# Expert-weight prefetch: a new on-chip area for two first quarters, quarter-granular ring placement with a semaphore per quarter, and a smaller DMA scratch

A Trainium2 kernel in raw Bass, reviewed for correctness before it was run.

## The reference

~~~python
import numpy as np
import jax, jax.numpy as jnp
from jax import lax
D_MODEL = 2048
BATCH = 1
SEQ = 256
DEPTH = 1
CHUNK = 64
D_MIX = D_MODEL
D_A = D_MIX // 2
D_B = D_MIX // 4
D_C = D_MIX - D_A - D_B
CONV_A = 3
GMLP_BLOCK = 128
HEADS_B = 4
HEAD_DIM_B = D_B // HEADS_B
CONV_C = 31
D_IN = 3 * D_A + 2 * D_B + 2 * D_C
N_EXPERTS = 32
N_GROUPS = 8
EXPERTS_PER_GROUP = N_EXPERTS // N_GROUPS
TOP_K = 2
D_EXPERT = D_MODEL // 4
MOE_BLOCK = 256
LN_EPS = 1e-5
DEEPNORM_ALPHA = (2 * DEPTH) ** 0.25
DEEPNORM_BETA = (8 * DEPTH) ** -0.25
kernel_name = "hybrid_conv_gmlp_conformer_grouped_moe_deepnorm"
def layer_norm(x, g, b):
    xf = x.astype(jnp.float32)
    mu = jnp.mean(xf, axis=-1, keepdims=True)
    var = jnp.mean(jnp.square(xf - mu), axis=-1, keepdims=True)
    y = (xf - mu) * lax.rsqrt(var + LN_EPS) * g.astype(jnp.float32) + b.astype(jnp.float32)
    return y.astype(x.dtype)
def causal_dwconv(x, w):
    k, c = w.shape
    return lax.conv_general_dilated(
        x, w[:, None, :].astype(x.dtype), window_strides=(1,), padding=[(k - 1, 0)],
        dimension_numbers=("NWC", "WIO", "NWC"), feature_group_count=c)
def spatial_mask(dtype):
    pos = np.arange(GMLP_BLOCK) // CHUNK
    return jnp.asarray(pos[None, :] <= pos[:, None], dtype=dtype)
def hybrid_mixer(x, w_in, conv_a, gate_ws, gate_bs, ln_v_g, ln_v_b,
                 conv_c, conv_c_b, ln_c_g, ln_c_b, w_out):
    bsz, seq, _ = x.shape
    h = jnp.einsum("bsd,de->bse", x, w_in)
    cuts = [int(c) for c in np.cumsum([D_A, D_A, D_A, D_B, D_B, D_C])]
    b_gate, c_gate, xa, u, v, ca, cg = jnp.split(h, cuts, axis=-1)
    y_a = b_gate * causal_dwconv(c_gate * xa, conv_a)
    vn = layer_norm(v, ln_v_g, ln_v_b)
    vb = vn.reshape(bsz, seq // GMLP_BLOCK, GMLP_BLOCK, HEADS_B, HEAD_DIM_B)
    ws = gate_ws * spatial_mask(gate_ws.dtype)[None]
    z = jnp.einsum("hij,bnjhd->bnihd", ws, vb) + gate_bs.T[None, None, :, :, None]
    y_b = u * z.reshape(bsz, seq, D_B)
    glu = ca * jax.nn.sigmoid(cg)
    y_c = causal_dwconv(glu, conv_c) + conv_c_b
    y_c = jax.nn.silu(layer_norm(y_c, ln_c_g, ln_c_b))
    y = jnp.concatenate([y_a, y_b, y_c], axis=-1)
    return jnp.einsum("bse,ed->bsd", y, w_out)
def grouped_moe(x, w_router, b_router, w1, w3, w2):
    bsz, seq, d = x.shape
    xt = x.reshape(-1, d)
    t = xt.shape[0]
    s = jax.nn.sigmoid(jnp.einsum("td,de->te", xt.astype(jnp.float32),
                                  w_router.astype(jnp.float32)))
    sel = (s + b_router.astype(jnp.float32)).reshape(t, N_GROUPS, EXPERTS_PER_GROUP)
    group_score = lax.top_k(sel, TOP_K)[0].sum(-1)
    g_idx = jnp.argmax(group_score, axis=-1)
    cand = jnp.take_along_axis(sel, g_idx[:, None, None], axis=1)[:, 0]
    _, local = lax.top_k(cand, TOP_K)
    e_idx = g_idx[:, None] * EXPERTS_PER_GROUP + local
    s_sel = jnp.take_along_axis(s, e_idx, axis=1)
    gates = s_sel / jnp.sum(s_sel, axis=-1, keepdims=True)
    m = t * TOP_K
    flat_e = e_idx.reshape(m)
    flat_t = jnp.arange(m, dtype=jnp.int32) // TOP_K
    flat_g = gates.reshape(m)
    order = jnp.argsort(flat_e)
    se = flat_e[order]
    counts = jnp.bincount(flat_e, length=N_EXPERTS)
    padded = (counts + MOE_BLOCK - 1) // MOE_BLOCK * MOE_BLOCK
    pend = jnp.cumsum(padded)
    pstart = pend - padded
    start = jnp.cumsum(counts) - counts
    dest = pstart[se] + jnp.arange(m) - start[se]
    n_blocks = -(-m // MOE_BLOCK) + N_EXPERTS
    p = n_blocks * MOE_BLOCK
    slot_t = jnp.full((p,), t, jnp.int32).at[dest].set(flat_t[order])
    slot_g = jnp.zeros((p,), jnp.float32).at[dest].set(flat_g[order])
    blk_e = jnp.minimum(jnp.searchsorted(pend, jnp.arange(n_blocks) * MOE_BLOCK, side="right"),
                        N_EXPERTS - 1)
    x_pad = jnp.concatenate([xt, jnp.zeros((1, d), xt.dtype)], axis=0)
    def expert_block(args):
        tok, e = args
        xb = x_pad[tok]
        hb = jax.nn.silu(xb @ w1[e]) * (xb @ w3[e])
        return hb @ w2[e]
    y_slots = lax.map(expert_block, (slot_t.reshape(n_blocks, MOE_BLOCK), blk_e))
    y_slots = y_slots.reshape(p, d) * slot_g[:, None].astype(y_slots.dtype)
    y = jax.ops.segment_sum(y_slots, slot_t, num_segments=t + 1)[:t]
    return y.reshape(bsz, seq, d)
def setup_inputs(seed: int = 0) -> dict:
    key = jax.random.key(seed)
    ks = jax.random.split(key, 24)
    L, D, E, F = DEPTH, D_MODEL, N_EXPERTS, D_EXPERT
    nrm = lambda k, shape, scale: jax.random.normal(k, shape, jnp.float32) * scale
    return {
        "x": nrm(ks[0], (BATCH, SEQ, D), 1.0),
        "ln_in_g": 1.0 + nrm(ks[1], (D,), 0.02),
        "ln_in_b": nrm(ks[2], (D,), 0.02),
        "w_in": nrm(ks[3], (L, D, D_IN), D ** -0.5),
        "conv_a": nrm(ks[4], (L, CONV_A, D_A), CONV_A ** -0.5),
        "gate_ws": nrm(ks[5], (L, HEADS_B, GMLP_BLOCK, GMLP_BLOCK), GMLP_BLOCK ** -0.5),
        "gate_bs": 1.0 + nrm(ks[6], (L, HEADS_B, GMLP_BLOCK), 0.1),
        "ln_v_g": 1.0 + nrm(ks[7], (L, D_B), 0.02),
        "ln_v_b": nrm(ks[8], (L, D_B), 0.02),
        "conv_c": nrm(ks[9], (L, CONV_C, D_C), CONV_C ** -0.5),
        "conv_c_b": nrm(ks[10], (L, D_C), 0.02),
        "ln_c_g": 1.0 + nrm(ks[11], (L, D_C), 0.02),
        "ln_c_b": nrm(ks[12], (L, D_C), 0.02),
        "w_out": nrm(ks[13], (L, D_MIX, D), DEEPNORM_BETA * D_MIX ** -0.5),
        "ln1_g": 1.0 + nrm(ks[14], (L, D), 0.02),
        "ln1_b": nrm(ks[15], (L, D), 0.02),
        "w_router": nrm(ks[16], (D, E), D ** -0.5),
        "b_router": nrm(ks[17], (E,), 0.01),
        "w1": nrm(ks[18], (L, E, D, F), D ** -0.5),
        "w3": nrm(ks[19], (L, E, D, F), D ** -0.5),
        "w2": nrm(ks[20], (L, E, F, D), DEEPNORM_BETA * F ** -0.5),
        "ln2_g": 1.0 + nrm(ks[21], (L, D), 0.02),
        "ln2_b": nrm(ks[22], (L, D), 0.02),
    }
def reference(x, ln_in_g, ln_in_b, w_in, conv_a, gate_ws, gate_bs, ln_v_g, ln_v_b,
              conv_c, conv_c_b, ln_c_g, ln_c_b, w_out, ln1_g, ln1_b,
              w_router, b_router, w1, w3, w2, ln2_g, ln2_b):
    h = layer_norm(x, ln_in_g, ln_in_b)
    for l in range(DEPTH):
        mix = hybrid_mixer(h, w_in[l], conv_a[l], gate_ws[l], gate_bs[l], ln_v_g[l], ln_v_b[l],
                           conv_c[l], conv_c_b[l], ln_c_g[l], ln_c_b[l], w_out[l])
        h = layer_norm(DEEPNORM_ALPHA * h + mix, ln1_g[l], ln1_b[l])
        ffn = grouped_moe(h, w_router, b_router, w1[l], w3[l], w2[l])
        h = layer_norm(DEEPNORM_ALPHA * h + ffn, ln2_g[l], ln2_b[l])
    return h
_drawn_inputs = setup_inputs
def setup_inputs(seed=0):
    import zlib
    import numpy as np
    out = dict(_drawn_inputs(seed))
    spreads = {}
    factors = {'ln_v_g': 8.0,
     'ln_v_b': 14.447,
     'conv_c_b': 3.38,
     'ln_c_g': 13.762,
     'ln_c_b': 8.0,
     'ln2_g': 7.641,
     'ln2_b': 7.818}
    for name, (base, spread) in spreads.items():
        noise = np.random.default_rng([zlib.crc32(name.encode()), seed]).standard_normal(out[name].shape)
        drawn = base * np.exp(spread * noise) if base else spread * noise
        out[name] = __import__('jax').numpy.asarray(drawn.astype(out[name].dtype))
    for name, factor in factors.items():
        out[name] = (out[name] * factor).astype(out[name].dtype)
    return out
~~~

## The kernel before

This version passed the check below.

Parts that the change does not touch are left out, as marked.

~~~python
from contextlib import ExitStack
import concourse.bass as bass
from concourse import mybir
P = 128
F32 = mybir.dt.float32
F32R = mybir.dt.float32r
I32 = mybir.dt.int32
ALU = mybir.AluOpType
ACT = mybir.ActivationFunctionType
AX_X = mybir.AxisListType.X
EPS = 1e-5
ALPHA = 2.0 ** 0.25
FAR = 1e30
def hybrid_layer(nc, x, ln_in_g, ln_in_b, w_in, conv_a, gate_ws, gate_bs, ln_v_g, ln_v_b,
                 conv_c, conv_c_b, ln_c_g, ln_c_b, w_out, ln1_g, ln1_b, w_router, b_router,
                 w1, w3, w2, ln2_g, ln2_b, out):
    _, SEQ, D = x.shape
    TT = SEQ // P
    KT = D // P
    TAPS_A, D_A = conv_a.shape[1:]
    TAPS_C, D_C = conv_c.shape[1:]
    HEADS = gate_ws.shape[1]
    BLK = gate_ws.shape[2]
    D_B = ln_v_g.shape[1]
    E = w_router.shape[1]
    FE = w1.shape[3]
    FT = FE // P
    CW = 512
    CT = CW // P
    NG, GE = 8, 4
    CAP = 64
    BLOCKS = SEQ // CAP
    PAIRS = E // 2
    NC = D // CW
    N_IN = w_in.shape[2] // CW
    N_OUT = NC
    N_MIX = N_IN + N_OUT
    STEP_UNITS = 12
    SLOTS = 8
    TWO = 2
    HALF = KT // 2
    SPLIT_FILLS = 32
    COMBINED = (4, 2)
    HELD = (STEP_UNITS - 2, STEP_UNITS - 1)
    LATE_ROWS = 2
    ROW_A = TAPS_C + 3
    ROWS = ROW_A + 2 * TAPS_A
    PAD_A, PAD_C = TAPS_A - 1, TAPS_C - 1
    assert TT == 2 and BLK == P and D_A == 2 * CW and D_B == D_C == CW and HEADS == CT
    assert TWO * STEP_UNITS % SLOTS == 0 and PAIRS % TWO == 0
    UNIT = 4
    UNITS = KT // UNIT
    U_LEN = UNIT * CW
    UNIT_FLOATS = 2 * U_LEN
    assert UNIT_FLOATS == HALF * CW == TT * D
    N_UNITS = N_MIX * UNITS
    SPLITS = 3
    PRODUCTS = ((0, 0), (0, 1), (1, 0))
    GROUPS = KT // 4
    in_order = [t * GROUPS + q for q in range(GROUPS) for t in range(TT)]
    brought = {g: (e, n) for e, groups in enumerate(((0, 1, 4, 2, 3), (5, 6, 7))) for n, g in enumerate(groups)}
    B0, C0, XA0 = 0, D_A, 2 * D_A
    U0 = 3 * D_A
    V0, CA0, CG0 = U0 + D_B, U0 + 2 * D_B, U0 + 2 * D_B + D_C
    in_cols = [CA0, CG0, V0, U0] + [c + h * CW for h in range(2) for c in (C0, XA0, B0)]
    N_FIRST = 4
    assert len(in_cols) == N_IN
    with ExitStack() as ctx:
        def sb(name, shape, dt=F32):
            return ctx.enter_context(nc.sbuf_tensor(name, shape, dt))
        def sem(name):
            return ctx.enter_context(nc.semaphore(name))
        def aligned():
            return (nc.sbuf_base + 31) // 32 * 32
        ring_at = aligned()
        ring = sb("ring", [P, SLOTS - 2, UNIT_FLOATS])
        slot0 = sb("slot0", [P, UNIT_FLOATS])
        area_a = sb("area_a", [P, TT, D])
        area_b = sb("area_b", [P, TT, D])
        c_at = aligned()
        area_c = sb("area_c", [P, KT, SEQ])
        d_at = aligned()
        area_d = sb("area_d", [P, KT, SEQ])
        area_g = sb("area_g", [P, 2, D])
        psum = ctx.enter_context(nc.psum_tensor("psum", [P, 8, CW], F32))
        raw_bytes = 4 * 2 * UNIT_FLOATS
        w_high = [nc.alloc_sbuf_tensor_at(f"w_high{b}", [P, UNIT, CW], F32R, offset=ring_at + raw_bytes + 4 * U_LEN * b)
                  for b in range(SPLITS)]
        w_low = [nc.alloc_sbuf_tensor_at(f"w_low{q}", [P, UNIT, CW], F32R, offset=ring_at + 4 * U_LEN * q)
                 for q in range(UNITS)]
        low_at = ring_at + raw_bytes + 4 * U_LEN * SPLITS
        APART = (c_at - low_at) // (4 * SEQ)
        assert APART * 4 * SEQ == c_at - low_at
        in_both = nc.alloc_sbuf_tensor_at("in_both", [P, APART + KT, SEQ], F32R, offset=low_at)
        in_part = [in_both[:, APART:APART + KT, :], in_both[:, 0:KT, :]]
        assert raw_bytes + 4 * (U_LEN * SPLITS + KT * SEQ) <= 4 * 5 * UNIT_FLOATS
        def raw_unit(u):
            u = u % UNITS
            return ring[:, u // 2, (u % 2) * U_LEN:(u % 2 + 1) * U_LEN].rearrange("p (k c) -> p k c", k=UNIT)
        flat_a = area_a[:].rearrange("p t d -> p (t d)")
        flat_g = area_g[:].rearrange("p t d -> p (t d)")
        def quarter(flat, n):
            return flat[:, n * CT * SEQ:(n + 1) * CT * SEQ]
        plain = quarter(flat_a, 0).rearrange("p (c s) -> p c s", c=CT)
        sigm = quarter(flat_a, 1).rearrange("p (c s) -> p c s", c=CT)
# ... lines 106 to 110 left out
        gate_shift = quarter(flat_g, 3)[:, 0:HEADS * BLK].rearrange("p (h i) -> p h i", h=HEADS)
        at = 0
        smalls = []
        for parts, width in ((CT, PAD_C + SEQ), (CT, PAD_A + SEQ), (1, CW), (CT, ROWS), (HEADS, BLK), (HEADS, BLK),
                             (1, P)):
            smalls.append(slot0[:, at:at + parts * width].rearrange("p (c s) -> p c s", c=parts))
            at += parts * width
        assert at <= UNIT_FLOATS
        glu, gated_x, rows_all, chan, ws_raw, ws_t, ln_all = smalls
        tile_sums = glu
# ... lines 121 to 146 left out
        y_high, y_low = (nc.alloc_sbuf_tensor_at(f"y_{name}", [P, 2, CW], F32R, offset=d_at + 4 * 2 * CW * i)
                         for i, name in enumerate(("high", "low")))
        silu_h, hidden, hidden_2, rt_2 = (flat_d[:, n * CW:(n + 1) * CW] for n in (4, 5, 6, 7))
        hidden_t = hidden_2.rearrange("p (f s) -> p f s", f=FT)
# ... lines 151 to 156 left out
        logit_bias = one_hot[:, 0].rearrange("p t s -> p (t s)")[:, 0:TT * E]
        slots = [slot0[:], flat_g, ring[:, SLOTS - 3, :]] + [ring[:, i, :] for i in range(SLOTS - 3)]
        rows_1 = router_w[0:2 * NC, 0:CW]
        logit_part = c_rstd[:, 0, :]
# ... lines 161 to 164 left out
        LAST_COLS = slice((NC - 1) * CW, NC * CW)
        scaled_row = c_rstd[:].rearrange("p r s -> p (r s)")
        gathered = area_c[:].rearrange("p k s -> p (k s)")[:, 0:KT * P].rearrange("p (k s) -> p k s", k=KT)
        hidden_t_2 = area_c[:].rearrange("p k s -> p (k s)")[:, KT * P:KT * P + CW].rearrange("p (f s) -> p f s", f=FT)
        one_hot_t_2 = nc.alloc_sbuf_tensor_at("one_hot_t_2", [P, TT, P], F32R, offset=c_at + 4 * (KT * P + CW))
        s_brt = sem("router_shift_loaded")
        s_rt, s_g2, s_gain = sem("router_weights_loaded"), sem("ln2_rows_loaded"), sem("gain_loaded")
        s_x = [sem(f"x_loaded{t}") for t in range(TT)]
        s_small, s_ws, s_g, s_vrow, s_out = (
            sem(n) for n in ("rows_loaded", "ws_loaded", "ln_rows_loaded", "v_rows_loaded", "stored"))
        raw_loaded = [sem(f"raw_unit_loaded{i}") for i in range(UNITS)]
        s_ln, ln_turned, ln_chan_ready = sem("ln_rows_loaded_small"), sem("ln_rows_turned"), sem("ln_chan_ready")
        h_cm_ready = [sem(f"h_channel_major_ready{i}") for i in range(2)]
        in_low_pool = sem("in_low_pool_ready")
        loaded = [sem(f"expert_half_loaded{i}") for i in range(SLOTS)]
        second_rows = [sem(f"late_second_quarters_loaded{i}") for i in range(3)]
        held_loaded = [sem(f"held_half_loaded{i}") for i in range(2)]
        loaded_again = [sem(f"expert_half_loaded_again{i}") for i in range(SLOTS)]
        s_wide, s_third, s_tail = ([sem(f"last_{name}_columns_loaded{f}") for f in range(FT)]
                                   for name in ("wide", "third", "fourth"))
        high_ready, low_ready = sem("high_ready"), sem("low_ready")
        in_high, in_low = sem("in_high_ready"), sem("in_low_ready")
        consts = sem("consts_ready")
        units_done = sem("units_done")
        experts_done = sem("expert_units_done")
        drained = [sem(f"psum_drained{i}") for i in range(3)]
        extra_ready, extra_drained = sem("extra_ready"), sem("extra_drained")
# ... lines 192 to 218 left out
            sem(f"last_columns_{name}") for name in ("normed", "turned", "scaled", "turned_back", "out"))
        half_hidden, half_turned, half_kept = sem("last_hidden_half"), sem("last_half_turned"), sem("last_half_kept")
        ht_ready, ht_drained = sem("hidden_t_ready"), sem("hidden_t_drained")
        gt_ready, gt_drained = sem("onehot_t_ready"), sem("onehot_t_drained")
        y_ready, y_drained = sem("y_ready"), sem("y_drained")
        comb_ready, comb_added = sem("combined_ready"), sem("combined_added")
        y_out, first_added = sem("y_out"), sem("last_combined_first_tile_added")
        def slot_of(m):
            assert m not in HELD
            return m % SLOTS if m < HELD[0] else (m - 2) % SLOTS
        LATE = STEP_UNITS * PAIRS - SLOTS - 2
        PRODUCTS_DONE = (STEP_UNITS - 1) * (PAIRS - 2) + 4 * UNITS + FT - 1
        def arrivals(m):
            return 16 * sum(2 if i < SPLIT_FILLS else 1
                            for i in range(m + 1) if i not in HELD and slot_of(i) == slot_of(m))
        SPREAD_BANK = 6
        def quarter_of(m, r):
            if m == HELD[1]:
                return flat_a[:, r * D:(r + 1) * D]
            if m == HELD[0]:
                return (flat_d[:, 0:D], area_c[:].rearrange("p k s -> p (k s)")[:, KT * P:KT * P + D])[r]
            return slots[slot_of(m)][:, r * D:(r + 1) * D]
        def chunk_psum(n):
            assert n not in WIDE
            b = 6 if n == 4 else 2 * (n % 3)
            return psum[:, b:b + 2, :]
        WIDE = {3: 0, 5: 0, 6: 4, 7: 0}
        def wide_psum(n):
            banks = psum[:, WIDE[n]:WIDE[n] + CT, :]
            return banks[:, :, 0:SEQ], banks[:, :, SEQ:2 * SEQ]
        def channel_psum(n):
            return chunk_psum(n).rearrange("p b (c s) -> p (b c) s", s=SEQ)
        def spread(row):
            return row.partition_broadcast(P)
        def group_of(g, t):
            half, r = divmod(g, 2)
            rows_of = area_a[:, t, half * D // 2:(half + 1) * D // 2].rearrange("p (s k) -> p k s", s=P)
            return (area_b[:, t, g * CW:(g + 1) * CW].rearrange("p (k s) -> p k s", k=UNIT),
                    rows_of[:, r * UNIT:(r + 1) * UNIT])
        block = ctx.enter_context(nc.Block())
        @block.sync
        def _(sp):
            for t in range(TT):
                sp.dma_start(area_a[:, t, :], x[0, t * P:(t + 1) * P, :]).then_inc(s_x[t], 16)
                if t == 0:
                    for r, src in enumerate((ln_in_g, ln_in_b)):
                        sp.dma_start(ln_rows[r * KT:(r + 1) * KT, :],
                                     src.rearrange("(k p) -> k p", p=P)).then_inc(s_ln, 16)
            def half_matrix(j, pair):
                part, i = divmod(j, 2)
                return (w1, w3, w2)[part // 2][0, 2 * pair + i].rearrange("(h p r) d -> h p (r d)", h=2, p=P)[part % 2]
            def load_small():
                sp.dma_start(rows[0:TAPS_C, :], conv_c[0]).then_inc(s_small, 16)
                for r, src in enumerate((conv_c_b, ln_c_g, ln_c_b)):
                    sp.dma_start(rows[TAPS_C + r:TAPS_C + r + 1, :], src).then_inc(s_small, 16)
                for h in range(2):
                    sp.dma_start(rows[ROW_A + h * TAPS_A:ROW_A + (h + 1) * TAPS_A, :],
                                 conv_a[0][:, h * CW:(h + 1) * CW]).then_inc(s_small, 16)
                sp.dma_start(ws_raw[:], gate_ws[0].rearrange("h i j -> i h j")).then_inc(s_ws, 16)
                sp.dma_start(b_rt[:], spread(b_router)).then_inc(s_brt, 16)
                sp.dma_start(w_rt, w_router.rearrange("(k p) e -> p k e", p=P)).then_inc(s_rt, 16)
            def load_norm_rows():
                for r, src in enumerate((ln1_g[0], ln1_b[0])):
                    sp.dma_start(gain[:, r, :].rearrange("p (h k) -> p h k", h=2),
                                 src.rearrange("(h p k) -> p h k", h=2, p=P)).then_inc(s_gain, 16)
                sp.wait_ge(w_sums_ready, 1)
                for r, src in enumerate((ln1_g[0], ln1_b[0])):
                    sp.dma_start(rows_1[r * NC:(r + 1) * NC, :],
                                 src.rearrange("(c w) -> c w", w=CW)).then_inc(s_rows, 16)
            def load_quarter(m, r):
                sp.dma_start(quarter_of(m, r), half_matrix(m % STEP_UNITS, m // STEP_UNITS)[:, r * D:(r + 1) * D]).then_inc(
                    held_loaded[HELD.index(m)] if m in HELD else loaded[slot_of(m)], 16)
            ahead = {UNITS * N_IN + 4 + i: at for i, at in enumerate(((2, 0), (2, 1), (7, 1), (0, 0), (0, 1), (1, 0), (1, 1)))}
            for u in range(N_UNITS):
                n, q = divmod(u, UNITS)
                if n < N_IN:
                    src = w_in[0][:, in_cols[n]:in_cols[n] + CW]
                else:
                    src = w_out[0][:, (n - N_IN) * CW:(n - N_IN + 1) * CW]
                if u >= UNITS:
                    sp.wait_ge(units_done, u - UNITS + 1)
                sp.dma_start(raw_unit(u), src.rearrange("(q k p) c -> q p k c", q=UNITS, p=P)[q]).then_inc(
                    raw_loaded[q], 16)
                if u == UNITS * (N_IN + 2) - 1:
                    load_norm_rows()
                    sp.wait_ge(y_b_done, 1)
                    sp.wait_ge(yc_done, CT)
                    sp.wait_ge(drained[0], 4)
                if u in ahead:
                    load_quarter(*ahead[u])
                if u == UNITS - 1:
                    load_small()
                    sp.dma_start(area_g[:, 0, :], spread(ln_in_g)).then_inc(s_g, 16)
                    sp.dma_start(area_g[:, 1, :], spread(ln_in_b)).then_inc(s_g, 16)
                    sp.wait_ge(ln_turned, 1)
                    for r, src in enumerate((ln1_g[0], ln1_b[0])):
                        sp.dma_start(ln_rows[r * KT:(r + 1) * KT, :], src.rearrange("(k p) -> k p", p=P)).then_inc(s_ln, 16)
            def load_expert_unit(m, j, pair):
                sp.dma_start(slots[slot_of(m)], half_matrix(j, pair)).then_inc(loaded[slot_of(m)], 16)
            def load_again(n, j, pair):
                sp.dma_start(slots[n % SLOTS], half_matrix(j, pair)).then_inc(loaded_again[n % SLOTS], 16)
            def last_unit_used(j):
                sp.wait_ge(experts_done, (STEP_UNITS - 1) * (PAIRS - 2) + 2 * UNITS + j // 2 * 2 + 2)
            def unit_used(it, j, r=1):
                if j < STEP_UNITS - 2 or r == 0:
                    sp.wait_ge(experts_done, (STEP_UNITS - 1) * it + j // 2 * 2 + r + 1)
                else:
                    sp.wait_ge(y_ready, NC * it + NC)
            for freed, quarters in ((UNITS - 3, ((3, 0), (HELD[0], 0))), (UNITS - 2, ((3, 1), (6, 0), (6, 1))),
                                    (UNITS - 1, ((4, 0), (5, 0))), (UNITS, ((4, 1), (5, 1), (7, 0), (HELD[0], 1)))):
                sp.wait_ge(units_done, N_UNITS - UNITS + freed)
                for m, r in quarters:
                    if (m, r) == (HELD[0], 0):
                        sp.wait_ge(half_summed, 1)
                    load_quarter(m, r)
            sp.wait_ge(normed, 2 * TT + UNITS // 2 * TT)
            sp.wait_ge(normed_late, 2 * TT)
            for r in range(2):
                load_quarter(HELD[1], r)
            N_HALVES = PAIRS * STEP_UNITS
            refills = [((m, m + 1), m - SLOTS) for m in range(SLOTS, HELD[0], 2)]
            refills += [((m, m + 1), m - HELD[0]) for m in range(STEP_UNITS, SLOTS + STEP_UNITS, 2)]
            refills += [((m, m + 1), m - SLOTS) for m in range(SLOTS + STEP_UNITS, SPLIT_FILLS, 2)]
            for both, held in refills:
                for r in range(2):
                    unit_used(held // STEP_UNITS, held % STEP_UNITS, r)
                    for m in both:
                        load_quarter(m, r)
            sp.wait_ge(logits_ready, 1)
            for r, src in enumerate((ln2_g[0], ln2_b[0])):
                sp.dma_start(last_rows_2[r * CT:(r + 1) * CT, :],
                             src[LAST_COLS].rearrange("(k p) -> k p", p=P)).then_inc(s_last_rows, 16)
            LAST = N_HALVES - 2 * SLOTS
            for m in range(SPLIT_FILLS, LAST):
                unit_used((m - SLOTS) // STEP_UNITS, (m - SLOTS) % STEP_UNITS)
                load_expert_unit(m, m % STEP_UNITS, m // STEP_UNITS)
            for n in range(SLOTS - 2):
                unit_used(PAIRS - 2, n)
                if n < HALF // 2:
                    load_expert_unit(LAST + n, n, PAIRS - 1)
                else:
                    load_expert_unit(LAST + n, n + UNITS, PAIRS - 2)
            def load_pair(m, j, pair):
                for r in range(2):
                    for i in range(2):
                        sp.dma_start(quarter_of(m + i, r), half_matrix(j + i, pair)[:, r * D:(r + 1) * D]).then_inc(
                            loaded[slot_of(m + i)] if r == 0 else second_rows[(m - LATE) // 2], 16)
            unit_used(PAIRS - 2, SLOTS - 2)
            load_pair(LATE, STEP_UNITS - 2, PAIRS - 2)
            for j in range(0, UNITS, 2):
                last_unit_used(j)
                load_pair(LAST + SLOTS + j, UNITS + j, PAIRS - 1)
            def load_columns(m, at, i, f, first, end, signal):
                rows_of = w2[0, E - 2 + i].rearrange("(h p r) d -> h p r d", h=2, p=P)[f // 2][:, f % 2]
                width = (end - first) * CW
                sp.dma_start(slots[slot_of(m)][:, at * width:(at + 1) * width], rows_of[:, first * CW:end * CW]).then_inc(signal, 16)
            last_unit_used(SLOTS - 4)
            for f in range(FT):
                for i in range(2):
                    load_columns(N_HALVES - 4 + i, f, i, f, 0, 2, s_wide[f])
            sp.wait_ge(y_ready, NC * (PAIRS - 1))
            for c, signal in ((2, s_third), (3, s_tail)):
                for f in range(FT):
                    for i in range(2):
                        load_columns(N_HALVES - 4 + c, FT * i + f, i, f, c, c + 1, signal[f])
            def load_ln2_rows():
                for r, src in enumerate((ln2_g[0], ln2_b[0])):
                    sp.dma_start(slot0[:, r * D:(r + 1) * D], spread(src)).then_inc(s_g2, 16)
            sp.wait_ge(flag_ready, 1)
            more = sp.value_load(overflow[0:1, 0:1], min_val=0, max_val=1)
            with sp.If(more > 0):
                sp.wait_ge(y_ready, NC * PAIRS)
                with sp.Fori(1, BLOCKS) as b:
                    with sp.Fori(0, PAIRS // TWO) as i2:
                        for n in range(TWO * STEP_UNITS):
                            s, j = divmod(n + STEP_UNITS - SLOTS, STEP_UNITS)
                            unit_used(PAIRS * b + TWO * i2 + (s - 1), j)
                            load_again(n, n % STEP_UNITS, TWO * i2 + n // STEP_UNITS)
                sp.wait_ge(y_ready, NC * PAIRS * BLOCKS)
                load_ln2_rows()
# ... lines 399 to 438 left out
        CONSTS = 9
        @block.tensor
        def _(pe):
# ... lines 442 to 514 left out
            def tokens(n, after=()):
# ... lines 516 to 519 left out
                for q in range(UNITS):
                    w = unit(UNITS * n + q)
                    if n == N_IN:
                        pe.wait_ge(in_high, TT * KT // 4 + (1 if q == 0 else UNITS))
                        pe.wait_ge(in_low, GROUPS + (1 if q == 0 else UNITS))
                    by_tile = n >= N_IN and q == UNITS - 1
                    order = [(k, t) for k in range(UNIT) for t in range(TT)]
# ... lines 527 to 605 left out
            def fold_part():
                pe.wait_ge(part_kept, 1)
                for t in range(TT):
                    pe.matmul(psum[:, 5, t * E:(t + 1) * E], logit_part[:, t * P:(t + 1) * P], fold[:],
                              start=t == 0, stop=False, skip_group_check=True)
            def logits_rest():
                for t in range(TT):
                    pe.wait_ge(r_kept, TT * (NC - 1) + t + 1)
                    for k in range(KT - CT, KT):
                        mm = pe.matmul(psum[:, 5, t * E:(t + 1) * E], area_d[:, k, t * P:(t + 1) * P],
                                       w_scaled[:, k, :], start=False, stop=k == KT - 1, skip_group_check=True)
                mm.then_inc(logits_ready, 1)
            def spread_rows(c):
# ... lines 619 to 625 left out
                mm.then_inc(rows_spread, 1)
            tokens(N_IN)
            tokens(N_IN + 1, {1: [(turn_sums, 0)]})
            tokens(N_IN + 2, {1: [(turn_sums, 1)], 2: [(logits_part, 0)]})
            tokens(N_IN + 3, {0: [(logits_part, 1)], 1: [(turn_sums, 2)], 2: [(logits_part, 2)]})
            turn_sums(3)
            logits_rest()
# ... lines 633 to 635 left out
            picks = rt[:, 5, :]
            pe.matmul(psum[:, 1, 0:2 * E], before[:], picks, start=True, stop=False, skip_group_check=True)
            pe.matmul(psum[:, 1, 2 * E:3 * E], ones[:], picks[:, 0:E], start=False, stop=False, skip_group_check=True)
            pe.matmul(psum[:, 1, E:3 * E], ones[:], picks, start=False, stop=True,
                      skip_group_check=True).then_inc(ranks_ready, 1)
            def gather(it, b, g):
                for j in range(4):
                    for t in range(TT):
                        mm = pe.matmul(psum[:, 2 + g % 2, j * P:(j + 1) * P],
                                       area_b[:, t, (4 * g + j) * P:(4 * g + j + 1) * P],
                                       one_hot[:, b, t, :], start=t == 0, stop=t == TT - 1)
                mm.then_inc(gather_ready, 1)
            def arrived(m):
                pair = (m // 2 * 2, m // 2 * 2 + 1)
                if m % 2 == 0:
                    for n in pair:
                        if n in HELD:
                            pe.wait_ge(held_loaded[HELD.index(n)], 16 * 2)
                        else:
                            pe.wait_ge(loaded[slot_of(n)], arrivals(n))
                elif LATE <= m < LATE + 6:
                    pe.wait_ge(second_rows[(m - LATE) // 2], 16 * 2)
                return [[quarter_of(n, r) for r in range(2)] for n in pair]
            def arrived_again(i2, n):
                fills = TWO * STEP_UNITS // SLOTS
                pair = (n // 2 * 2, n // 2 * 2 + 1)
                if n % 2 == 0:
                    for one in pair:
                        pe.wait_ge(loaded_again[one % SLOTS], 16 * fills * (i2 - PAIRS // TWO) + 16 * (one // SLOTS + 1))
                return [[slots[one % SLOTS][:, r * D:(r + 1) * D] for r in range(2)] for one in pair]
            def combine(it, c):
                if c == 0:
# ... lines 668 to 671 left out
                for t in range(TT):
                    bank = COMBINED[c % 2] + t
                    pe.matmul(psum[:, bank, :], one_hot_t[:, t, :], y_high[:, c % 2, :], start=True, stop=False)
                    mm = pe.matmul(psum[:, bank, :], one_hot_t[:, t, :], y_low[:, c % 2, :], start=False, stop=True)
                mm.then_inc(comb_ready, 1)
            def combine_apart(it, c):
# ... lines 678 to 680 left out
                pe.wait_ge(comb_added, NC * it + c - 1)
                last = c == NC - 1
                if last:
                    for t in range(TT):
                        pe.matmul(psum[:, 2 + t, :], ident[:], area_a[:, t, LAST_COLS], start=True, stop=False)
                pe.wait_ge(y_drained, NC * it + c + 1)
                for t in range(TT):
                    bank = 2 * (c % 2) + t
                    pe.matmul(psum[:, bank, :], one_hot_t_2[:, t, :], y_high[:, c % 2, :], start=not last, stop=False)
                    mm = pe.matmul(psum[:, bank, :], one_hot_t_2[:, t, :], y_low[:, c % 2, :], start=False, stop=True)
                    if last and t == 0:
                        mm.then_inc(tile0_combined, 1)
                mm.then_inc(comb_ready, 1)
            def slot_gates(it, b):
# ... lines 695 to 699 left out
                mm.then_inc(slot_gates_ready, 1)
            def unit_products(it, s, halves_of, behind, first=False, row=None, units=range(2 * UNITS)):
                for j in units:
                    if j < UNITS:
# ... lines 704 to 726 left out
            def turn_hidden(it, s):
# ... lines 728 to 733 left out
                mm.then_inc(gt_ready, 1)
            def turn_between(it, s, first=False):
                pe.wait_ge(onehot_ready, it + 2)
                if not first:
# ... lines 738 to 742 left out
            def hidden_rows(f, halves):
# ... lines 744 to 751 left out
                if f < FT - 1:
                    mm.then_inc(experts_done, 1)
            def step(it, first=False):
                s = it % TWO
                row = it - LATE_ROWS if LATE_ROWS <= it < LATE_ROWS + NC else None
# ... lines 757 to 762 left out
            def step_again(i2, s):
# ... lines 764 to 770 left out
                for c in range(NC):
                    combine(it, c)
            def last_rows(f, c, halves, signal):
                pe.wait_ge(signal[f], 16 * 2)
                for i in range(2):
                    mm = pe.matmul(psum[i * CAP:(i + 1) * CAP, 4 + c, :], hidden_t_2[:, f, i * CAP:(i + 1) * CAP],
# ... lines 777 to 851 left out
            with pe.Else():
                pe.nop()
            def turn_columns(src, bank, signal):
                for j in range(CT):
                    mm = pe.transpose(psum[:, bank, j * P:(j + 1) * P], src[:, j * P:(j + 1) * P], ident[:])
                mm.then_inc(signal, 1)
            for t in range(TT):
                pe.wait_ge(last_normed, t + 1)
# ... lines 860 to 864 left out
        def _(act):
# ... lines 866 to 894 left out
            def input_high(g):
# ... lines 896 to 898 left out
                at = slice(k, k + 4), slice(t * P, (t + 1) * P)
                act.activation(in_part[0][:, at[0], at[1]], area_d[:, at[0], at[1]], ACT.Copy).then_inc(in_high, 1)
            root(1, slice(0, 1))
            normalise_tile(0)
# ... lines 903 to 953 left out
            def output_high(q):
                act.wait_ge(units_done, UNITS * (N_IN - 1) + q + 1)
                if q == 0:
                    act.wait_ge(drained[0], 3)
# ... lines 958 to 1012 left out
            def keep_gathered(it, groups):
                for g in groups:
# ... lines 1015 to 1018 left out
                    ins.then_inc(gather_drained, 1)
            def keep_y_high(it, c, close=False):
                act.wait_ge(y_ready, NC * it + c + 1)
                if c >= 2 or close:
# ... lines 1023 to 1035 left out
            def step(it, behind):
# ... lines 1037 to 1041 left out
                if behind:
                    keep_y_high(it - 1, 2)
                    keep_y_high(it - 1, 3)
                act.wait_ge(experts_done, (STEP_UNITS - 1) * it + UNITS)
                act.activation(silu_h, psum[:, 0, :], ACT.Silu).then_inc(silu_ready, 1)
                keep_gathered(it + 1, (0,))
                keep_turned(it, hidden_t, one_hot_t)
                keep_gathered(it + 1, (1,))
            def last_step():
                it = PAIRS - 1
                keep_slot_gates(it)
                keep_gathered(it, (2, 3))
                act.wait_ge(experts_done, (STEP_UNITS - 1) * (it - 1) + 3 * UNITS)
                act.activation(silu_h, psum[:, 0, :], ACT.Silu).then_inc(silu_ready, 1)
                def halves(ap):
# ... lines 1057 to 1101 left out
        def _(dve):
# ... lines 1103 to 1200 left out
            def add_parts(n, dst):
                dve.wait_ge(wide_kept, list(WIDE).index(n) + 1)
                return v.tensor_tensor(dst, dst, wide_psum(n)[1], ALU.add)
            def gate_b():
# ... lines 1205 to 1211 left out
            def add_tiles(src, first, summed):
                pair = tile_sums[:, first:first + 2, 0:SEQ]
                link(v.tensor_tensor(pair, src[:, 0:2, :], src[:, 2:4, :], ALU.add))
                v.tensor_tensor(pair[:, 0, :], pair[:, 0, :], pair[:, 1, :], ALU.add).then_inc(summed, 1)
            def sum_c():
                dve.wait_ge(conv_c_step, TAPS_C * CT)
# ... lines 1218 to 1263 left out
            def gate_a(a):
# ... lines 1265 to 1268 left out
                if a == 0:
                    link(add_parts(n, dst))
                v.tensor_tensor(dst, work, dst if a == 0 else channel_psum(n), ALU.mult).then_inc(drained[0], 1)
            def low_output(q, turn):
                dve.wait_ge(in_high, TT * KT // 4 + turn + 1)
# ... lines 1274 to 1276 left out
            def residual(n):
                cols = slice((n - N_IN) * CW, (n - N_IN + 1) * CW)
                for t in range(TT):
                    if t == 0:
                        dve.wait_ge(tile0_done, n - N_IN + 1)
                    else:
                        dve.wait_ge(units_done, UNITS * (n + 1))
# ... lines 1284 to 1286 left out
                    if t == 0:
                        dve.wait_ge(first_sums, n - N_IN + 1)
                    else:
                        dve.wait_ge(drained[n % 3], n // 3 + 1)
# ... lines 1291 to 1397 left out
            NGT = TT * NG
# ... lines 1399 to 1449 left out
            def place_ahead(it, s, behind):
                if behind:
                    dve.wait_ge(gt_ready, it)
                place(it + 1, 1 - s)
            def hide(it, last=False):
                dve.wait_ge(silu_ready, it + 1)
                dve.wait_ge(slot_gates_kept, it + 1)
                if last:
                    dve.wait_ge(experts_done, PRODUCTS_DONE)
                else:
                    dve.wait_ge(experts_done, (STEP_UNITS - 1) * it + 2 * UNITS)
                for h in range(2):
                    cols = slice(h * CW // 2, (h + 1) * CW // 2)
# ... lines 1463 to 1470 left out
            def keep_y_low(it, c):
                dve.wait_ge(y_high_ready, NC * it + c + 1)
                v.tensor_tensor(y_low[:, c % 2, :], psum[:, 4 + c, :], y_high[:, c % 2, :].bitcast(F32),
                                ALU.subtract).then_inc(y_drained, 1)
            def keep_combined(c, at):
                dve.wait_ge(comb_ready, c + 1)
                cols = slice(c * CW, (c + 1) * CW)
                v.tensor_scalar(area_a[:, 0, cols], psum[:, at, :], 1.0, None, ALU.mult)
                v.tensor_scalar(area_a[:, 1, cols], psum[:, at + 1, :], 1.0, None, ALU.mult).then_inc(comb_added, 1)
            def add_combined(it, c, at, done=False, fresh=False):
                if fresh:
                    return keep_combined(c, at)
# ... lines 1483 to 1491 left out
            def add_last(c):
                dve.wait_ge(comb_ready, NC * (PAIRS - 1) + c + 1)
                cols = slice(c * CW, (c + 1) * CW)
                for t in range(TT):
                    v.tensor_tensor(area_a[:, t, cols], area_a[:, t, cols], psum[:, 2 * (c % 2) + t, :],
                                    ALU.add).then_inc(comb_added if t == TT - 1 else first_added, 1)
            def last_statistics(c, t):
                cols = slice(c * CW, (c + 1) * CW)
# ... lines 1500 to 1505 left out
            def last_two_columns():
# ... lines 1507 to 1516 left out
                dve.wait_ge(stats_done, NC)
            def lows_and_adds(it, done, fresh=False):
                for c in range(0, NC, 2):
                    for i in range(2):
# ... lines 1521 to 1588 left out
            for m in range(2 * TT):
                h, t = divmod(m, TT)
                cols = slice(0, D // 2) if h == 0 else slice(D // 2, D - CW)
                link(v.scalar_tensor_tensor(out=area_b[:, t, cols], in0=area_a[:, t, cols], scalar=mv[:, t, 0:1],
                                            in1=ln2_scale[:, cols], op0=ALU.subtract, op1=ALU.mult))
                if m == 0:
                    norm_scale(6, slice(0, TT))
                    dve.wait_ge(scale_ready, TT * 3)
                v.scalar_tensor_tensor(out=area_b[:, t, cols], in0=area_b[:, t, cols], scalar=rstd[:, t, 2:3],
                                       in1=ln2_shift[:, cols], op0=ALU.mult, op1=ALU.add).then_inc(y_out, 1)
_INS = ["x", "ln_in_g", "ln_in_b", "w_in", "conv_a", "gate_ws", "gate_bs", "ln_v_g", "ln_v_b", "conv_c",
        "conv_c_b", "ln_c_g", "ln_c_b", "w_out", "ln1_g", "ln1_b", "w_router", "b_router", "w1", "w3", "w2",
        "ln2_g", "ln2_b"]
def kernel(**inputs):
    import numpy as _np
    import concourse.bacc as _bacc
    from concourse import mybir as _mybir
    from concourse.bass_utils import run_bass_kernel_spmd as _run
    nc = _bacc.Bacc("TRN2", target_bir_lowering=False, num_devices=1)
    arrays, args = {}, []
    for name in _INS:
        a = _np.ascontiguousarray(inputs[name])
        arrays[f"in_{name}_dram"] = a
        args.append(nc.dram_tensor(f"in_{name}_dram", a.shape, _mybir.dt.from_np(a.dtype), kind="ExternalInput").ap())
    shape = inputs["x"].shape
    args.append(nc.dram_tensor("out_0_dram", shape, _mybir.dt.float32, kind="ExternalOutput").ap())
    hybrid_layer(nc, *args)
    r = _run(nc, [arrays], core_ids=[0])
    return r.results[0]["out_0_dram"]
~~~

## The change

The change starts more of the first expert pair's weights while the mixer is still running. It adds `area_e`, which holds the first quarters of halves 8 and 9, and pays for the space by shrinking the dynamic DMA scratch. The remaining split fills then move through the eight ring slots one quarter earlier, with `place_of` mapping each quarter to a slot and part. Each part has its own arrival semaphore, so the tensor engine waits only for the quarter it is about to use.

~~~diff
--- before.py
+++ after.py
@@ -41,8 +41,9 @@
     HALF = KT // 2
     SPLIT_FILLS = 32
     COMBINED = (4, 2)
     HELD = (STEP_UNITS - 2, STEP_UNITS - 1)
+    BESIDE = (STEP_UNITS - 4, STEP_UNITS - 3)
     LATE_ROWS = 2
     ROW_A = TAPS_C + 3
     ROWS = ROW_A + 2 * TAPS_A
     PAD_A, PAD_C = TAPS_A - 1, TAPS_C - 1
@@ -81,8 +82,9 @@
         area_c = sb("area_c", [P, KT, SEQ])
         d_at = aligned()
         area_d = sb("area_d", [P, KT, SEQ])
         area_g = sb("area_g", [P, 2, D])
+        area_e = sb("area_e", [P, TT, D])
         psum = ctx.enter_context(nc.psum_tensor("psum", [P, 8, CW], F32))
         raw_bytes = 4 * 2 * UNIT_FLOATS
         w_high = [nc.alloc_sbuf_tensor_at(f"w_high{b}", [P, UNIT, CW], F32R, offset=ring_at + raw_bytes + 4 * U_LEN * b)
                   for b in range(SPLITS)]
@@ -175,9 +177,10 @@
         raw_loaded = [sem(f"raw_unit_loaded{i}") for i in range(UNITS)]
         s_ln, ln_turned, ln_chan_ready = sem("ln_rows_loaded_small"), sem("ln_rows_turned"), sem("ln_chan_ready")
         h_cm_ready = [sem(f"h_channel_major_ready{i}") for i in range(2)]
         in_low_pool = sem("in_low_pool_ready")
-        loaded = [sem(f"expert_half_loaded{i}") for i in range(SLOTS)]
+        loaded = [[sem(f"expert_{part}_loaded{i}") for part in ("half", "second_quarter")] for i in range(SLOTS)]
+        beside_loaded = [sem(f"beside_quarter_loaded{i}") for i in range(2)]
         second_rows = [sem(f"late_second_quarters_loaded{i}") for i in range(3)]
         held_loaded = [sem(f"held_half_loaded{i}") for i in range(2)]
         loaded_again = [sem(f"expert_half_loaded_again{i}") for i in range(SLOTS)]
         s_wide, s_third, s_tail = ([sem(f"last_{name}_columns_loaded{f}") for f in range(FT)]
@@ -227,18 +230,36 @@
             assert m not in HELD
             return m % SLOTS if m < HELD[0] else (m - 2) % SLOTS
         LATE = STEP_UNITS * PAIRS - SLOTS - 2
         PRODUCTS_DONE = (STEP_UNITS - 1) * (PAIRS - 2) + 4 * UNITS + FT - 1
-        def arrivals(m):
-            return 16 * sum(2 if i < SPLIT_FILLS else 1
-                            for i in range(m + 1) if i not in HELD and slot_of(i) == slot_of(m))
+        def place_of(m, r):
+            assert m not in HELD and (m, r) not in [(n, 0) for n in BESIDE]
+            if m < SLOTS:
+                at = 2 * (m // 2) + r
+            elif m in BESIDE:
+                at = SLOTS
+            else:
+                at = SLOTS + 1 + 2 * ((m - STEP_UNITS) // 2) + r
+            return 2 * (at // 2 % (SLOTS // 2)) + m % 2, at % 2
+        split_places = [place_of(m, r) for m in range(SPLIT_FILLS) if m not in HELD
+                        for r in range(2) if (m, r) not in [(n, 0) for n in BESIDE]]
+        split_keys = [(m, r) for m in range(SPLIT_FILLS) if m not in HELD
+                      for r in range(2) if (m, r) not in [(n, 0) for n in BESIDE]]
+        def arrivals(m, r=0):
+            slot, part = place_of(m, r) if m < SPLIT_FILLS else (slot_of(m), 0)
+            last = split_keys.index((m, r)) if m < SPLIT_FILLS else len(split_keys) - 1
+            whole = sum(slot_of(i) == slot for i in range(SPLIT_FILLS, m + 1))
+            return 16 * (split_places[:last + 1].count((slot, part)) + whole)
         SPREAD_BANK = 6
         def quarter_of(m, r):
             if m == HELD[1]:
                 return flat_a[:, r * D:(r + 1) * D]
             if m == HELD[0]:
                 return (flat_d[:, 0:D], area_c[:].rearrange("p k s -> p (k s)")[:, KT * P:KT * P + D])[r]
-            return slots[slot_of(m)][:, r * D:(r + 1) * D]
+            if m in BESIDE and r == 0:
+                return area_e[:, BESIDE.index(m), :]
+            slot, part = place_of(m, r) if m < SPLIT_FILLS else (slot_of(m), r)
+            return slots[slot][:, part * D:(part + 1) * D]
         def chunk_psum(n):
             assert n not in WIDE
             b = 6 if n == 4 else 2 * (n % 3)
             return psum[:, b:b + 2, :]
@@ -285,11 +306,19 @@
                 for r, src in enumerate((ln1_g[0], ln1_b[0])):
                     sp.dma_start(rows_1[r * NC:(r + 1) * NC, :],
                                  src.rearrange("(c w) -> c w", w=CW)).then_inc(s_rows, 16)
             def load_quarter(m, r):
-                sp.dma_start(quarter_of(m, r), half_matrix(m % STEP_UNITS, m // STEP_UNITS)[:, r * D:(r + 1) * D]).then_inc(
-                    held_loaded[HELD.index(m)] if m in HELD else loaded[slot_of(m)], 16)
+                if m in HELD:
+                    signal = held_loaded[HELD.index(m)]
+                elif m in BESIDE and r == 0:
+                    signal = beside_loaded[BESIDE.index(m)]
+                else:
+                    slot, part = place_of(m, r)
+                    signal = loaded[slot][part]
+                sp.dma_start(quarter_of(m, r),
+                             half_matrix(m % STEP_UNITS, m // STEP_UNITS)[:, r * D:(r + 1) * D]).then_inc(signal, 16)
             ahead = {UNITS * N_IN + 4 + i: at for i, at in enumerate(((2, 0), (2, 1), (7, 1), (0, 0), (0, 1), (1, 0), (1, 1)))}
+            ahead |= {UNITS * (N_IN - 4 + 2 * i): (m, 0) for i, m in enumerate(BESIDE)}
             for u in range(N_UNITS):
                 n, q = divmod(u, UNITS)
                 if n < N_IN:
                     src = w_in[0][:, in_cols[n]:in_cols[n] + CW]
@@ -313,9 +342,9 @@
                     sp.wait_ge(ln_turned, 1)
                     for r, src in enumerate((ln1_g[0], ln1_b[0])):
                         sp.dma_start(ln_rows[r * KT:(r + 1) * KT, :], src.rearrange("(k p) -> k p", p=P)).then_inc(s_ln, 16)
             def load_expert_unit(m, j, pair):
-                sp.dma_start(slots[slot_of(m)], half_matrix(j, pair)).then_inc(loaded[slot_of(m)], 16)
+                sp.dma_start(slots[slot_of(m)], half_matrix(j, pair)).then_inc(loaded[slot_of(m)][0], 16)
             def load_again(n, j, pair):
                 sp.dma_start(slots[n % SLOTS], half_matrix(j, pair)).then_inc(loaded_again[n % SLOTS], 16)
             def last_unit_used(j):
                 sp.wait_ge(experts_done, (STEP_UNITS - 1) * (PAIRS - 2) + 2 * UNITS + j // 2 * 2 + 2)
@@ -335,16 +364,14 @@
             sp.wait_ge(normed_late, 2 * TT)
             for r in range(2):
                 load_quarter(HELD[1], r)
             N_HALVES = PAIRS * STEP_UNITS
-            refills = [((m, m + 1), m - SLOTS) for m in range(SLOTS, HELD[0], 2)]
-            refills += [((m, m + 1), m - HELD[0]) for m in range(STEP_UNITS, SLOTS + STEP_UNITS, 2)]
-            refills += [((m, m + 1), m - SLOTS) for m in range(SLOTS + STEP_UNITS, SPLIT_FILLS, 2)]
-            for both, held in refills:
-                for r in range(2):
-                    unit_used(held // STEP_UNITS, held % STEP_UNITS, r)
-                    for m in both:
-                        load_quarter(m, r)
+            filled = [(m, r) for m in range(0, SPLIT_FILLS, 2) if m not in HELD for r in range(2) if (m, r) != (BESIDE[0], 0)]
+            for i, (m, r) in enumerate(filled[SLOTS:]):
+                held, part = filled[i]
+                unit_used(held // STEP_UNITS, held % STEP_UNITS, part)
+                for n in (m, m + 1):
+                    load_quarter(n, r)
             sp.wait_ge(logits_ready, 1)
             for r, src in enumerate((ln2_g[0], ln2_b[0])):
                 sp.dma_start(last_rows_2[r * CT:(r + 1) * CT, :],
                              src[LAST_COLS].rearrange("(k p) -> k p", p=P)).then_inc(s_last_rows, 16)
@@ -361,9 +388,9 @@
             def load_pair(m, j, pair):
                 for r in range(2):
                     for i in range(2):
                         sp.dma_start(quarter_of(m + i, r), half_matrix(j + i, pair)[:, r * D:(r + 1) * D]).then_inc(
-                            loaded[slot_of(m + i)] if r == 0 else second_rows[(m - LATE) // 2], 16)
+                            loaded[slot_of(m + i)][0] if r == 0 else second_rows[(m - LATE) // 2], 16)
             unit_used(PAIRS - 2, SLOTS - 2)
             load_pair(LATE, STEP_UNITS - 2, PAIRS - 2)
             for j in range(0, UNITS, 2):
                 last_unit_used(j)
@@ -646,14 +673,21 @@
                                        one_hot[:, b, t, :], start=t == 0, stop=t == TT - 1)
                 mm.then_inc(gather_ready, 1)
             def arrived(m):
                 pair = (m // 2 * 2, m // 2 * 2 + 1)
-                if m % 2 == 0:
+                if m < SPLIT_FILLS and pair[0] not in HELD:
+                    for n in pair:
+                        if n in BESIDE and m % 2 == 0:
+                            pe.wait_ge(beside_loaded[BESIDE.index(n)], 16)
+                        else:
+                            slot, part = place_of(n, m % 2)
+                            pe.wait_ge(loaded[slot][part], arrivals(n, m % 2))
+                elif m % 2 == 0:
                     for n in pair:
                         if n in HELD:
                             pe.wait_ge(held_loaded[HELD.index(n)], 16 * 2)
                         else:
-                            pe.wait_ge(loaded[slot_of(n)], arrivals(n))
+                            pe.wait_ge(loaded[slot_of(n)][0], arrivals(n))
                 elif LATE <= m < LATE + 6:
                     pe.wait_ge(second_rows[(m - LATE) // 2], 16 * 2)
                 return [[quarter_of(n, r) for r in range(2)] for n in pair]
             def arrived_again(i2, n):
@@ -1603,9 +1637,9 @@
     import numpy as _np
     import concourse.bacc as _bacc
     from concourse import mybir as _mybir
     from concourse.bass_utils import run_bass_kernel_spmd as _run
-    nc = _bacc.Bacc("TRN2", target_bir_lowering=False, num_devices=1)
+    nc = _bacc.Bacc("TRN2", target_bir_lowering=False, num_devices=1, dynamic_dma_scratch_size=256)
     arrays, args = {}, []
     for name in _INS:
         a = _np.ascontiguousarray(inputs[name])
         arrays[f"in_{name}_dram"] = a
~~~

## The check

The check is the build for the chip, then a run in the instruction-level simulator with its race detector on. The run must end, and the outputs must be finite and agree with the reference within bounds. The ways it can end:

A. it passes
B. a data race: two accesses to the same memory (SBUF, PSUM or DRAM) that nothing orders, a PSUM bank conflict among them
C. a semaphore race: a wait that different increments can meet, or an increment or clear that is not ordered with a wait and can change what the wait sees
D. deadlock or hang: instructions wait on each other for ever, whether the build finds the cycle, the simulator stops, or the run times out
E. NaN or inf turns up in an output or on the way
F. wrong values: finite, but they differ from the reference by more than the check allows
G. a read of memory that was never written or still holds another tile's data, or an access out of bounds
H. the build refuses the kernel: no space, an operand or instruction that the hardware rules do not allow, or a check of the builder such as low-precision accumulation
I. the chip stops the program with an error

## The review, before the run

Constants: `STEP_UNITS` 12, `SLOTS` 8, `SPLIT_FILLS` 32, `HELD` (10, 11), `BESIDE` (8, 9). Unit `m` of the tensor engine uses quarter `m % 2` of halves `m//2*2` and the next. Each step adds 11 to `experts_done`, and its last unit signals `y_ready`.

**Space and semaphores.** The large areas grow from 192 to 208 KiB per partition. The SBUF page of the Trainium skill gives 224 KiB active on trn2, less a 16 KiB descriptor scratch. Cutting the scratch to 256 bytes returns nearly all that `area_e` needs. The small tensors and any GpSimd DMA are not shown, so a build refusal remains possible. Ten semaphores are added. The `alloc_sbuf_tensor_at` offsets depend only on tensors before `area_g`, so they keep their relations.

**`area_e`.** The `ahead` keys 24 and 32 do not collide with 44 to 50. The memory is fresh, written once per half, and `beside_loaded` is awaited before unit 8. Safe.

**Early fills.** For `m < 8`, `place_of` gives slot `m`, part `r`, as before. Safe.

**Split refills.** `filled` has 29 entries, whose index equals `at`. Entry 8+i replaces entry i in the same slot and part, and `unit_used` waits for exactly that quarter. For example, (8,1) replaces (0,0) after `experts_done >= 1`, and (12,0) replaces (0,1) after 2. Safe, and no wait cycle appears.

**Arrival counts.** For slot 6, part 0, the split uses are `at` 6, 14 and 22, so (24,1) waits for 48. Whole half 32 then waits for 64. The whole fills and `load_pair` add 16 to part 0, matching `whole`. Safe. Waiting on odd units relies on `arrived` being called per unit, which the existing `second_rows` branch already requires.

**Handover from split fills to whole fills.** This deserves the least trust. The unchanged loop is `for m in range(SPLIT_FILLS, LAST): unit_used((m - SLOTS) // STEP_UNITS, (m - SLOTS) % STEP_UNITS)`, followed by one DMA over all of `slots[slot_of(m)]`. It assumes the slot holds both quarters of half `m - 8`. That was true before. Now the ring is shifted by one quarter:

- `place_of(24, 1)`: `at` = 22, slot 6, part 0.
- `place_of(26, 0)`: `at` = 23, slot 6, part 1.
- `slot_of(32)` = 30 % 8 = 6.

Half 32 waits for `unit_used(2, 0)`, which is `experts_done >= 22 + 0 + 1 + 1 = 24`. That frees (24,1). Quarter (26,0) is read by unit 2 of step 2, which brings the count only to 25. The DMA therefore overwrites slot 6, part 1, with no order against the matmuls that still read it. It is not ordered after the arrival of (26,0) either, because the tensor engine waits on `loaded[6][1]` for that quarter only before unit 2.

The odd half behaves the same way: half 33 against (27,0) in slot 7. Half 34 goes to slot 0 on a wait for 26, while (28,0) there needs 27. Half 36 goes to slot 2 on a wait for 28, while (30,0) there needs 29. Half 38 is safe: slot 4 holds (24,0) and (30,1), and its wait is 30.

Nothing earlier on the sync engine closes the gap. The last split refill, (30,1), waits only for `y_ready >= 8`, the end of step 1, and `logits_ready` is an early event. DMA issue order gives no cover: the skill's DMA page says two DMAs are ordered only by a wait on the first's completion semaphore, and it would not protect the matmul's read anyway.

Queue timing may still leave the values right, but the race detector should report the unordered write against the read.

Chances: A 6, B 84, C 2, D 1, E 0, F 2, G 1, H 4, I 0.

Forecast: B

## The result

The version failed with a data race.

~~~text
RaceCondition: Single-core race (core 0)
WRITE(ring) without proper synchronization with prior op WRITE(ring) that updates expert_second_quarter_loaded6 to 48, but this WRITE only waited on expert_second_quarter_loaded6 >= 32. Both are SDMA packets (numbered per (queue, engine) ring, over the whole run, in the order their producers registered them): prior is packets on HWDGE queue of SP (qSPDynamicHW) engines 0,1,2,3,4,5,6,7,8,9,10,11,12,13,14,15 (#129 on engine 0); current is packets on HWDGE queue of SP (qSPDynamicHW) engines 0,1,2,3,4,5,6,7,8,9,10,11,12,13,14,15 (#143 on engine 0): same ring (engine 0), but no packet from #129 up  [cut]
Prior Instruction I-272 :  SP DMACopy wait:S[expert_units_done]>=18 out=[dt.float32@ring_set+14336:[[24576, 128], [1, 2048]]] in=[dt.float32@in_w1_dram_set+4718592:[[4096, 128], [1, 2048]]] queue=qSPDynamicHW mode=Copy oob_is_err=True cce_op=AluOpType.bypass single_packet=False ant_dge_precooked=True  update:S[expert_second_quarter_loaded6]+=16
Current Instruction I-293 :  SP DMACopy wait:S[expert_units_done]>=24 out=[dt.float32@ring_set+12288:[[24576, 128], [1, 4096]]] in=[dt.float32@in_w2_dram_set+4194304:[[4096, 128], [1, 4096]]] queue=qSPDynamicHW mode=Copy oob_is_err=True cce_op=AluOpType.bypass single_packet=False ant_dge_precooked=True  update:S[expert_half_loaded6]+=16
~~~

## The repair

A later version passed the same check. Against the failing version:

~~~diff
--- before.py
+++ after.py
@@ -371,19 +371,23 @@
                 unit_used(held // STEP_UNITS, held % STEP_UNITS, part)
                 for n in (m, m + 1):
                     load_quarter(n, r)
             sp.wait_ge(logits_ready, 1)
             for r, src in enumerate((ln2_g[0], ln2_b[0])):
                 sp.dma_start(last_rows_2[r * CT:(r + 1) * CT, :],
                              src[LAST_COLS].rearrange("(k p) -> k p", p=P)).then_inc(s_last_rows, 16)
             LAST = N_HALVES - 2 * SLOTS
             for m in range(SPLIT_FILLS, LAST):
-                unit_used((m - SLOTS) // STEP_UNITS, (m - SLOTS) % STEP_UNITS)
+                if m < SPLIT_FILLS + SLOTS - 2:
+                    ahead_of = m // 2 * 2 - SLOTS + 2
+                    unit_used(ahead_of // STEP_UNITS, ahead_of % STEP_UNITS, 0)
+                else:
+                    unit_used((m - SLOTS) // STEP_UNITS, (m - SLOTS) % STEP_UNITS)
                 load_expert_unit(m, m % STEP_UNITS, m // STEP_UNITS)
             for n in range(SLOTS - 2):
                 unit_used(PAIRS - 2, n)
                 if n < HALF // 2:
                     load_expert_unit(LAST + n, n, PAIRS - 1)
                 else:
                     load_expert_unit(LAST + n, n + UNITS, PAIRS - 2)
             def load_pair(m, j, pair):
                 for r in range(2):
~~~

## Why

**The fault.** The split fills were shifted by one quarter in the ring, but the loop that takes over after them was left as it stood:

`unit_used((m - SLOTS) // STEP_UNITS, (m - SLOTS) % STEP_UNITS)`

This wait was derived for a slot that still holds both quarters of half `m - 8`. Before the change that was so. After it, at the handover, the two parts of a slot belong to different halves.

**The first trip, m = 32.** `slot_of(32)` is 30 % 8 = 6. The last split fills there follow from `place_of`:

- (24,1): `at` = 22, so slot 6, part 0.
- (26,0): `at` = 23, so slot 6, part 1.

The loop calls `unit_used(2, 0)`, a wait for 11·2 + 0 + 1 + 1 = 24. That count comes from unit 1 of step 2, which uses (24,1). Quarter (26,0) belongs to unit 2, which makes the count 25. Before unit 2 the tensor engine also waits for the arrival of (26,0), so a count of 24 implies neither its arrival nor its use.

**The tool's message.** The numbers match this trip.

- I-272 writes ring offset 14336 = 3·4096 + 2048. `ring[:, 3, :]` is slot 6, so this is part 1. Its source offset in `w1`, 4718592, is expert 4, second half, which is half 26. Its wait of 18 is `unit_used(1, 6, 0)`, the release of (18,0).
- It raises `expert_second_quarter_loaded6` to 48. The uses of that part are (6,1), (18,0) and (26,0), at 16 each.
- I-293 writes all 4096 floats from offset 12288. Its `w2` offset, 4194304, is expert 4, first half, which is half 32. It waits for 24.

The newest arrival that 24 implies in part 1 of slot 6 is that of (18,0), at 32. Hence "only waited on expert_second_quarter_loaded6 >= 32".

**The repair.** For `m < SPLIT_FILLS + SLOTS - 2`, that is m = 32 to 37, the wait becomes `unit_used(ahead_of // STEP_UNITS, ahead_of % STEP_UNITS, 0)` with `ahead_of = m // 2 * 2 - SLOTS + 2`:

| halves | old waits to | new wait | quarters that need it |
|---|---|---|---|
| 32, 33 | 24 | 25 | (26,0), (27,0) |
| 34, 35 | 26 | 27 | (28,0), (29,0) |
| 36, 37 | 28 | 29 | (30,0), (31,0) |

This is a cure. The signal now comes after the unit that waited for the arrival of the second part and read it, so it orders the new write after both the earlier write and the reads. The part 0 quarter belongs to an earlier unit and is covered too.

The `else` line keeps the old wait, which is right from m = 38 on. Slot 4 then holds (24,0) and (30,1), and the wait of 30 is the use of (30,1). From m = 40 on, a slot holds one whole half again.

No other line differs. `area_e`, the split semaphores, `arrivals` and `dynamic_dma_scratch_size=256` stayed as they were in the version that passed, so none of them had to change.

**Not settled.** Only one report is shown. That halves 33 to 37 raced as well is arithmetic, not run one by one. Whether any value came out wrong is not shown.

## On a chip

The hazard is real on a chip: half 32's DMA could replace (26,0) before or while unit 2 reads it, or the two writes could land out of order, giving wrong weights with no error. The DMA page of the Trainium skill says that a later descriptor's completion does not prove that an earlier one has finished writing, even on the same engine and queue. How often the timing would expose it is not shown.

## The review in hindsight

The review was right, and on the same quarter and the same overwriting DMA that the tool named. The deciding step was to place the last split quarters by number and set them against the untouched loop: "Half 32 waits for `unit_used(2, 0)`, which is `experts_done >= 22 + 0 + 1 + 1 = 24`. That frees (24,1)." From there (26,0), used only at 25, was the open quarter.

One detail differed. It expected the detector to "report the unordered write against the read", whereas the report printed is write against write, between the fill of (26,0) and the fill of half 32. The review had stated that missing order too: "It is not ordered after the arrival of (26,0) either." It also closed the likely excuse, issue order on one queue, with the DMA page. Its list of needed counts, 25, 27 and 29 with half 38 safe, is exactly the range that the repair covers.

## What to carry to other kernels

When a ring buffer's mapping is shifted or made finer, check the first trips of every loop that still uses the old mapping, above all at the handover between the two. For each slot, list what lies in every part of it and take the latest release count among them; a wait derived from "the item one lap ago" has to be derived anew once the slot contains parts of other items. Do not let DMA issue order on one queue stand in for that wait: a wait on the first DMA's completion, or on work that itself waited for it, orders the two writes, and the reads of the old data have to be waited for as well.
